# A change to a kernel

A Trainium2 kernel in raw Bass. Each change is traced through the code before it is run; then its result is given, and at the end why.

## The inputs

From the reference program:

~~~python
D_MODEL = 2048
BATCH = 1
SEQ = 256
DEPTH = 1
N_META = 16
EPS = 1e-6
HG_HEADS = 8
HG_KDIM = 128
HG_VDIM = 128
HG_WIDTH_K = HG_HEADS * HG_KDIM
HG_WIDTH_V = HG_HEADS * HG_VDIM
HG_CHUNK = 64
AT_HEADS = 8
AT_HDIM = 128
AT_WIDTH = AT_HEADS * AT_HDIM
IDX_HEADS = 16
IDX_HDIM = 64
IDX_TOPK_MAX = 256
Q_BLOCK = 128
D_FF = 5632
CONV_W = 3
IN_SIZES = (HG_WIDTH_K, HG_WIDTH_K, HG_WIDTH_V, HG_WIDTH_V,
            AT_WIDTH, AT_WIDTH, AT_WIDTH,
            IDX_HEADS * IDX_HDIM, IDX_HDIM, IDX_HEADS,
            D_MODEL, D_MODEL)
D_IN = sum(IN_SIZES)
kernel_name = "hgrn2_dsa_gated_hybrid_block"
_drawn_inputs = setup_inputs
def setup_inputs(seed: int = 0) -> dict:
    key = jax.random.key(seed)
    ks = jax.random.split(key, 20)
    nrm = jax.random.normal
    f32 = jnp.float32
    def gain(k, shape):
        return 1.0 + 0.02 * nrm(k, shape, f32)
    return {
        "x": nrm(ks[0], (BATCH, SEQ, D_MODEL), f32),
        "meta_tokens": nrm(ks[1], (N_META, D_MODEL), f32),
        "attn_norm_w": gain(ks[2], (DEPTH, D_MODEL)),
        "w_in": nrm(ks[3], (DEPTH, D_MODEL, D_IN), f32) * D_MODEL ** -0.5,
        "hgrn_lb_logits": 0.5 * nrm(ks[4], (DEPTH + 1, HG_WIDTH_K), f32),
        "hgrn_norm_w": gain(ks[5], (DEPTH, HG_VDIM)),
        "idx_k_norm_w": gain(ks[6], (DEPTH, IDX_HDIM)),
        "w_branch_hgrn": nrm(ks[7], (DEPTH, HG_WIDTH_V, D_MODEL), f32) * HG_WIDTH_V ** -0.5,
        "w_branch_dsa": nrm(ks[8], (DEPTH, AT_WIDTH, D_MODEL), f32) * AT_WIDTH ** -0.5,
        "w_out": nrm(ks[9], (DEPTH, D_MODEL, D_MODEL), f32) * D_MODEL ** -0.5,
        "ffn_norm_w": gain(ks[10], (DEPTH, D_MODEL)),
        "w_ffn_gate": nrm(ks[11], (DEPTH, D_MODEL, D_FF), f32) * D_MODEL ** -0.5,
        "w_ffn_up": nrm(ks[12], (DEPTH, D_MODEL, D_FF), f32) * D_MODEL ** -0.5,
        "ffn_conv_w": nrm(ks[13], (DEPTH, CONV_W, D_FF), f32) * CONV_W ** -0.5,
        "ffn_conv_b": 0.01 * nrm(ks[14], (DEPTH, D_FF), f32),
        "w_ffn_down": nrm(ks[15], (DEPTH, D_FF, D_MODEL), f32) * D_FF ** -0.5,
        "final_norm_w": gain(ks[16], (D_MODEL,)),
    }
def setup_inputs(seed=0):
    import zlib
    import numpy as np
    out = dict(_drawn_inputs(seed))
    spreads = {}
    factors = {'attn_norm_w': 2.87,
     'hgrn_lb_logits': 2.773,
     'hgrn_norm_w': 6.902,
     'idx_k_norm_w': 3.861,
     'ffn_norm_w': 3.937,
     'ffn_conv_b': 28.5,
     'final_norm_w': 8.42}
    for name, (base, spread) in spreads.items():
        noise = np.random.default_rng([zlib.crc32(name.encode()), seed]).standard_normal(out[name].shape)
        drawn = base * np.exp(spread * noise) if base else spread * noise
        out[name] = __import__('jax').numpy.asarray(drawn.astype(out[name].dtype))
    for name, factor in factors.items():
        out[name] = (out[name] * factor).astype(out[name].dtype)
    return out
~~~

## The kernel

This version passes the check below. Parts that the changes do not touch are left out, as marked.

~~~python
from contextlib import ExitStack
import concourse.bass as bass
from concourse import mybir
F32 = mybir.dt.float32
F32R = mybir.dt.float32r
ACT = mybir.ActivationFunctionType
ALU = mybir.AluOpType
AX = mybir.AxisListType
ds = bass.ds
P = 128
D = 2048
KT = D // P
META, SEQ = 16, 256
T = META + SEQ
T0 = META - 2
TQ = T - T0
HEADS = 8
# ... lines 18 to 20 left out
CH = 16
NC = T // CH
# ... lines 23 to 32 left out
U_GATE = U_QFI + 24
U_ATT = U_GATE + 32
U_G = U_ATT + 24
U_MERGE = U_G + 8
# ... lines 37 to 42 left out
C_HQ, C_HG, C_AQ, C_IQ, C_IK, C_IW, C_GA, C_GB = 0, 3072, 4096, 7168, 8192, 8256, 8272, 10320
# ... lines 44 to 46 left out
V_C2, V_FIN, V_C = 0, 44, 60
UPDATE_BANKS = (3, 4, 6, 7)
ZB = HEADS * T * 4
class Steps:
    def __init__(self, sem):
        self.sem, self.base, self.per, self.i, self.j = sem, 0, 0, None, 0
# ... lines 53 to 59 left out
    def link(self, eng, ins):
        ins.then_inc(self.sem, 1)
        self.j += 1
        eng.wait_ge(self.sem, self.value())
def hybrid_block(nc, x, meta_tokens, attn_norm_w, w_in, hgrn_lb_logits, hgrn_norm_w, idx_k_norm_w,
# ... lines 65 to 67 left out
    with ctx:
# ... lines 69 to 71 left out
        def at(name, offset, shape, dt=F32):
            size = 4
            for n in shape[1:]:
                size *= n
            assert offset + size <= SLAB, (name, offset + size)
            return nc.alloc_sbuf_tensor_at(name, shape, dt, offset=ORIGIN + offset, align_bytes=8)
# ... lines 78 to 87 left out
        R = [133120 + ZB * j for j in range(9)]
        BIAS = R[8]
        STG = BIAS + 2304
        CON = STG + 4112
# ... lines 92 to 97 left out
        band = at("band", R[3], [P, HEADS, T])
        band_rows = at("band_rows", R[6], [CH, HEADS, T])
# ... lines 100 to 110 left out
        diff = [at(f"diff{a}", R[5] + 2176 * a, [P, 2 * NC, CH]) for a in range(2)]
        pairs = [at(f"pairs{a}", R[5] + 4352 + 2176 * a, [P, 2 * NC, CH]) for a in range(2)]
        z_att = at("z_att", R[4], [P, 24, T])
# ... lines 114 to 120 stand in the diff
        qkv_st = at("qkv_st", STG, [P, 3, T])
        probs = at("probs", R[7], [P, 2, T])
        v_keys = at("v_keys", R[7] + 2176, [P, 3, P])
# ... lines 124 to 127 left out
        ya_hi = at("ya_hi", R[4], [P, HEADS, TQ], F32R)
        ya_lo = at("ya_lo", R[5], [P, HEADS, TQ], F32R)
# ... lines 130 to 132 left out
        yh_hi = at("yh_hi", R[0], [P, HEADS, TQ], F32R)
        yh_lo = at("yh_lo", R[1], [P, HEADS, TQ], F32R)
        gates = [at(f"gates{a}", R[6] + 2064 * a, [P, 2, TQ]) for a in range(4)]
        h_res = at("h_res", R[0], [P, KT, TQ])
        x_st = [at(f"x_st{a}", R[3] + 3072 * a, [P, 3, 256]) for a in range(2)]
        h_sq = at("h_sq", R[7], [P, TQ])
        ssq = at("ssq", R[7] + 1032, [P, TQ])
# ... lines 140 to 144 left out
        f_sq = [at(f"f_sq{a}", R[0] + 16512 + 2048 * a, [P, 2, SEQ]) for a in range(8)]
        f_rs = at("f_rs", R[0] + 16512 + 16384, [P, SEQ])
# ... lines 147 to 150 left out
        ones = at("ones", CON + 512, [P, P])
# ... lines 152 to 154 left out
        vec_c = at("vec_c", CON + 1888, [P, V_C])
        eps = at("eps", CON + 2144, [P, 1])
        spare = at("spare", CON + 2152, [P, 6])
# ... lines 158 to 162 left out
        ps = [ctx.enter_context(nc.psum_tensor(f"ps{i}", [P, 512], F32)) for i in range(8)]
        gate_spill = nc.dram_tensor("gate_spill", (P, 2 * KT, TQ), F32).ap()
        def sem(name):
            return ctx.enter_context(nc.semaphore(name))
        landed = [sem("landed0"), sem("landed1")]
        hi_ready = sem("hi_ready")
        lo_ready = sem("lo_ready")
        projected = sem("projected")
        z_free = sem("z_free")
        gates_free = sem("gates_free")
        merge_free = sem("merge_free")
# ... lines 174 to 210 left out
        band_taken = sem("band_taken")
# ... lines 212 to 216 left out
        spilled = [sem("spilled0"), sem("spilled1")]
        band_zeroed = sem("band_zeroed")
        band_spread = sem("band_spread")
        pads_zeroed = sem("pads_zeroed")
        staged = sem("staged")
        turned = sem("turned")
        tok_copied = sem("tok_copied")
        step_done = sem("step_done")
        state_ready = sem("state_ready")
# ... lines 226 to 236 left out
        ya_ready = sem("ya_ready")
# ... lines 238 to 245 left out
        yh_ready = sem("yh_ready")
# ... lines 247 to 254 left out
        ssq_ready = sem("ssq_ready")
        ssq_sum = sem("ssq_sum")
# ... lines 257 to 260 left out
        conv_ready = sem("conv_ready")
        silu_ready = sem("silu_ready")
        hid_ready = sem("hid_ready")
# ... lines 264 to 270 stand in the diff
        f_turned = sem("f_turned")
        f_copied = sem("f_copied")
        stored = sem("stored")
# ... lines 274 to 276 left out
        w_cols = w_in[0].rearrange("(k p) n -> p k n", p=P)
# ... lines 278 to 288 left out
        def _(sp):
            sp.dma_start(x_tok[0][0:META, :], meta_tokens).then_inc(x_in[0], 16)
            for t in range(2):
                sp.dma_start(x_tok[1 + t][:], x_rows[:, t, :]).then_inc(x_in[1 + t], 16)
# ... lines 293 to 296 left out
            for tile, row, src, n in rows:
                sp.dma_start(vec_rows[row:row + n, tile, :],
                             src.rearrange("a (r c) -> (a r) c", c=P)).then_inc(vec_in, 16)
# ... lines 300 to 304 left out
            def load(p, slot, source, guarded=True):
                if guarded:
                    sp.wait_ge(lo_ready, 2 * p - 2)
                sp.dma_start(raw[slot][:], source).then_inc(landed[slot], 16)
            def columns(first, count, source, c0):
                with sp.Fori(0, count // 2) as i:
                    for b in range(2):
                        load(2 * i + (first + b), (first + b) % 2, source[:, :, ds(512 * i + (c0 + 256 * b), 256)])
            load(0, 0, w_cols[:, :, C_IQ:C_IQ + 256], False)
            load(1, 1, w_cols[:, :, C_IQ + 256:C_IQ + 512], False)
            columns(2, 2, w_cols, C_IQ + 512)
            p = U_KI // 2
            sp.wait_ge(lo_ready, 2 * p - 2)
            for c, src, n in ((0, C_IK, 64), (64, C_IK, 64), (128, C_IW, 16)):
# ... lines 319 to 325 stand in the diff
                    p = U_MERGE // 2 + b
                    sp.wait_ge(lo_ready, 4 * i + (2 * p - 2))
                    for branch, src in ((0, bh_cols), (1, bd_cols)):
                        sp.dma_start(raw_b[p % 2][:, branch, :, :], src[:, :, ds(512 * i + 256 * b, 256)])\
                          .then_inc(landed[p % 2], 16)
            columns(U_OUT // 2, 8, wo_cols, 0)
            for half, (u_ff, u_down) in enumerate(((U_FF, U_DOWN), (U_FF2, U_DOWN2))):
                with sp.Fori(0, FH // 2) as i:
# ... lines 334 to 336 left out
                def down(p, slot, row):
                    sp.wait_ge(lo_ready, 2 * p - 2)
                    sp.dma_start(raw_d[slot], wd_rows[:, row, :]).then_inc(landed[slot], 16)
                first = u_down // 2
# ... lines 341 to 344 left out
            for j in range(4):
                for t in range(2):
                    sp.wait_ge(f_copied, 2 * j + t + 1)
                    cols = slice(512 * j, 512 * j + 512)
                    sp.dma_start(out[0, P * t:P * t + P, cols], out_tok[:, t, cols]).then_inc(stored, 16)
            sp.wait_ge(stored, 8 * 16)
        @block.gpsimd
        def _(pool):
            steps = Steps(pool_step)
            for tile in (ident, bias2, onehot):
                pool.memset(tile[:], 0.0).then_inc(pool_step, 1)
            pool.memset(ones[:], 1.0).then_inc(consts, 1)
# ... lines 357 to 379 left out
            for t in range(2):
                pool.wait_ge(chosen, t + 1)
                pool.affine_select(out=bias[:, t, :], in_=bias[:, t, :], compare_op=ALU.is_ge, fill=-BIG,
# ... lines 383 to 390 stand in the diff
            pool.wait_ge(prep_done, 4)
            def stage(c, slot):
# ... lines 393 to 398 stand in the diff
                pool.tensor_copy(a_st[slot][:], band[:, :, tok]).then_inc(staged, 1)
            for c in range(2):
                stage(c, c)
            with pool.Fori(1, 8) as i:
# ... lines 403 to 405 left out
            pool.wait_ge(step_done, 2 * (NC - 1) - 2)
# ... lines 407 to 411 left out
            pool.wait_ge(step_done, 2 * NC)
# ... lines 413 to 417 left out
            def gate_pair(n, slot):
                pool.dma_start(gates[slot][:], gate_spill[:, :, :].rearrange("p (g k) t -> p g k t", g=2)
                               [:, :, n, :]).then_inc(gate_in[slot], 16)
# ... lines 421 to 429 left out
            def x_panel(slot, cols):
                pool.dma_start(x_st[slot][:, 1:3, :], x_rows[:, :, cols]).then_inc(x_st_in[slot], 16)
                pool.dma_start(x_st[slot][0:META, 0, :], meta_tokens[:, cols]).then_inc(x_st_in[slot], 16)
# ... lines 433 to 444 stand in the diff
                x_panel(b, slice(256 * b, 256 * b + 256))
            with pool.Fori(0, 3) as i:
                steps.enter(i, 8)
                for b in range(2):
                    pool.wait_ge(xt_turned, 4 * i + (2 * b + 2))
                    x_panel(b, ds(512 * i + (512 + 256 * b), 256))
                    for a in range(2):
# ... lines 452 to 465 stand in the diff
            def products(acc, s, ks, mov_hi, mov_lo, wk=None, first=0, last=KT - 1):
                for k in ks:
                    mm(acc, w_hi[s][:, k, :], mov_hi(k), start=(k == first), stop=False)
                    mm(acc, w_hi[s][:, k, :], mov_lo(k), start=False, stop=False)
                    ins = mm(acc, w_lo[s][:, k, :], mov_hi(k), start=False, stop=(k == last))
                return ins
            def tokens(t0, hi=u_hi, lo=u_lo, end=T):
                return lambda k: hi[:, k, t0:end], lambda k: lo[:, k, t0:end]
            def project(n, s, bank, t0, parts=((0, KT),), between=()):
                pe.wait_ge(lo_ready, n + 1)
                for q, (a, b) in enumerate(parts):
                    ins = products(ps[bank][:, 0:T - t0], s, range(a, b), *tokens(t0))
                    if q == len(parts) - 1:
                        ins.then_inc(projected, 1)
# ... lines 480 to 488 left out
            def first_units(n, ks):
                for k in ks:
                    pe.wait_ge(lo_ready, n + 1)
                    pe.wait_ge(ul_ready, k + 1)
                    ins = products(ps[n][:, 0:TQ], n, (k,), *tokens(T0))
                    if k == KT - 1:
                        ins.then_inc(projected, 1)
            beside = {9: (0, 0, 4), 10: (0, 4, 5), 11: (0, 5, 6), 12: (0, 6, 7), 13: (0, 7, 8), 14: (1, 0, 4),
                      15: (1, 4, 8)}
            for k in range(KT):
                if k >= 6:
                    pe.wait_ge(ul_ready, k - 5)
                bank, cols = ps[2 + k % 6], slice(P * k, P * k + P)
# ... lines 502 to 516 left out
            def key_squares():
                pe.wait_ge(key_sq, 1)
                mm(ps[2][:, 0:T], ones[:], k_sq[:], start=True, stop=True).then_inc(key_sum, 1)
# ... lines 520 to 544 left out
            with pe.Fori(0, 4) as i:
                for u in range(8):
# ... lines 547 to 549 left out
                    if u == 0:
                        pe.wait_ge(band_taken, i + 1)
                    for s in (2 * u, 2 * u + 1):
                        pe.wait_ge(pair_ready, 16 * i + (s + 1))
                        for a in range(2):
                            o = ps[2 + a][0:CH, 0:T].rearrange("p (c t) -> p c t", t=CH)[:, :, s:CH]
# ... lines 556 to 573 stand in the diff
                    ins = mm(o[:, CH * j:CH * j + CH], state[:, h0 + j, :], q_st[slot][:, h0 + j, :],
                             start=False, stop=True, skip_group_check=True)
                if update:
                    for j in range(4):
                        tok = slice(32 * j, 32 * j + CH)
                        ins = mm(ps[UPDATE_BANKS[j]][:, 0:P], kv_tok[tok, 0, :], kv_tok[tok, 1, :],
                                 start=True, stop=True)
                ins.then_inc(step_done, 1)
# ... lines 582 to 586 left out
            with pe.Fori(0, 2) as i:
                for u in range(12):
                    n = U_ATT + u
                    pe.wait_ge(z_free, 12 * i + (n - 32 + 1))
                    cuts, jobs = [0], []
                    for j, (t_turn, t_step) in enumerate(when[u % 3]):
                        kk, slot, h0, st = half_chunk(i, 4 * (u // 3) + u % 3 + j)
                        cuts += [t_turn, t_step]
                        jobs += [lambda a=(slot, h0, st): turn(*a), lambda a=(kk, slot, h0, st): step(*a)]
# ... lines 596 to 604 stand in the diff
                    pe.wait_ge(o_std, h - 5)
                mm(ps[2 + h % 6][:, 0:TQ], ones[:], o_sq[:, h, :], start=True, stop=True).then_inc(o_sum, 1)
            pe.wait_ge(o_std, HEADS)
            with pe.Fori(0, 2) as i:
                for u in range(4):
# ... lines 610 to 627 left out
                    def values(i=i, u=u):
                        pe.wait_ge(p_copied, 8 * i + 2 * (u + 1))
                        pe.wait_ge(ya_ready, 4 * i + (u + 1))
                        mm(ps[2][:, 0:TQ], v_keys[0:CH, 0, :], p_meta[:], start=True, stop=False)
                        mm(ps[2][:, 2:TQ], v_keys[:, 1, :], p_keys[:, 0, :], start=False, stop=False)
                        mm(ps[2][:, 2:TQ], v_keys[:, 2, :], p_keys[:, 1, :], start=False, stop=True)\
                            .then_inc(pv_done, 1)
# ... lines 635 to 656 stand in the diff
                for u in range(4):
                    n = U_OUT + u
                    if u % 2 == 0:
                        pe.wait_ge(x_st_in[u // 2], 32 * i + 32)
                    pe.wait_ge(out_free, 4 * i + (u + 1))
                    bank = 4 + u % 2
                    for t in range(2):
                        nc.tensor.transpose(ps[bank][:, META + P * t:META + P * t + P],
                                            x_st[u // 2][:, 1 + t, P * (u % 2):P * (u % 2) + P], ident[:])
                    nc.tensor.transpose(ps[bank][:, 0:META], x_st[u // 2][0:META, 0, P * (u % 2):P * (u % 2) + P],
                                        ident[0:META, 0:META]).then_inc(xt_turned, 1)
                    pe.wait_ge(lo_ready, 4 * i + (n + 1))
                    for k in range(KT):
                        if u == 0 and k >= 14:
                            pe.wait_ge(m_ready, k + 1)
# ... lines 672 to 678 stand in the diff
                    ins = products(ps[4 * half + u][:, 0:cols], (u_ff + u) % 4, ks, *tokens(t0, m_hi, m_lo, TQ))
                    if ks[-1] == KT - 1:
                        ins.then_inc(projected, 1)
                if half == 0:
                    pe.wait_ge(out_free, 18)
                    pe.wait_ge(lo_ready, u_ff + 3)
                    for k in range(KT):
# ... lines 686 to 688 left out
                    pe.wait_ge(lo_ready, u_ff + 4)
# ... lines 690 to 692 left out
                with pe.Fori(1 - half, FH // 2) as i:
                    for u in range(4):
                        pe.wait_ge(lo_ready, 4 * i + (u_ff + u + 1))
                        pe.wait_ge(ff_taken, 4 * i + (2 * FH * half + u + 1))
                        gate_up(u, range(KT))
                def down(n, s, u, tile, half=half):
                    pe.wait_ge(lo_ready, n + 1)
                    first = isinstance(tile, int) and tile == 0
# ... lines 701 to 712 left out
                    ins.then_inc(projected, 1)
# ... lines 714 to 718 left out
                down(u_down + 1, (u_down + 1) % 4, 1, 0)
                pe.wait_ge(hidl_ready, FH * (half + 1))
                with pe.Fori(0, 5) as i:
# ... lines 722 to 736 stand in the diff
                                                  h_res[:, k, 2 + P * t:2 + P * t + P], ident[:])
                    ins.then_inc(f_turned, 1)
        @block.scalar
        def _(act):
# ... lines 741 to 743 left out
            def round_unit(n, m, landed_at):
                if m > 3:
                    act.wait_ge(projected, n - 3)
# ... lines 747 to 779 left out
            activation(spare[:, 0:1], eps[:], ACT.Sqrt).then_inc(gates_free, 2)
            activation(spare[:, 1:2], eps[:], ACT.Copy).then_inc(relu_done, 4)
# ... lines 782 to 789 left out
            activation(x_tok[2][:], x_tok[2][:], ACT.Copy, scale=rstat[:, 2:3]).then_inc(x_normed, 1)
# ... lines 791 to 831 left out
            def gate_unit(i, u, split):
# ... lines 833 to 847 left out
                if u >= 2:
                    act.wait_ge(spilled[b], 64 * i + 16 * (u // 2))
                act.wait_ge(projected, 8 * i + (U_GATE + u + 1))
                activation(gate_st[b][:], ps[(U_GATE + u) % 2][:, 0:TQ], ACT.Copy).then_inc(gates_free, 1)
                act.wait_ge(gates_free, 8 * i + (u + 3))
                act.dma_start(gate_spill[:, ds(8 * i + u, 1), :].rearrange("p a t -> p (a t)"), gate_st[b][:])\
                    .then_inc(spilled[b], 16)
                if u == 7:
# ... lines 856 to 867 stand in the diff
            def att_unit(i, u, split):
                k = 4 * (u // 3) + u % 3
                if u % 3 == 2:
                    copy_tok(16 * i + k)
                    split()
                    copy_tok(16 * i + (k + 1))
                else:
# ... lines 875 to 886 stand in the diff
                act.wait_ge(o_sum, h + 1)
                activation(o_rs[:, h, :], ps[2 + h % 6][:, 0:TQ], ACT.Sqrt, bias=eps[:], scale=1.0 / P)\
                    .then_inc(o_std, 1)
            def head_unit(i, u, split):
                h1 = 4 * i + (u + 1)
                act.wait_ge(v_turned, h1)
                activation(v_keys[0:CH, 0, :], ps[6][0:CH, 0:P], ACT.Copy).then_inc(v_copied, 1)
                activation(v_keys[:, 1:3, :], ps[6][:, P:3 * P].rearrange("p (a b) -> p a b", a=2), ACT.Copy)\
# ... lines 895 to 903 left out
                activation(p_keys[:].rearrange("p a b -> p (a b)"), ps[6][:], ACT.Copy).then_inc(p_copied, 1)
                activation(p_meta[:], ps[7][0:CH, 0:TQ], ACT.Copy).then_inc(p_copied, 1)
# ... lines 906 to 910 left out
            act.wait_ge(z_free, U_MERGE - 32 + 2)
            for h in range(HEADS + 1):
                if h < HEADS:
                    activation(z_g[:, h, :], z_g[:, h, :], ACT.Silu).then_inc(g_ready, 1)
                if h:
                    act.wait_ge(o_gated, h)
                    activation(yh_hi[:, h - 1, :], z_v[:, h - 1, T0:T], ACT.Copy).then_inc(yh_hi_ready, 1)
# ... lines 918 to 927 left out
            def out_unit(i, u, split):
                act.wait_ge(xt_turned, 4 * i + (u + 1))
                settle()
                activation(h_res[:, ds(4 * i + u, 1), :].rearrange("p a t -> p (a t)"), ps[4 + u % 2][:, T0:T],
                           ACT.Copy).then_inc(xt_ready, 1)
                split()
            loop(U_OUT, 4, 4, out_unit, early=1)
            act.wait_ge(ssq_sum, 1)
            activation(h_rs[:], ps[6][:, 0:TQ], ACT.Sqrt, bias=eps[:], scale=1.0 / D).then_inc(h_std, 1)
            for k in range(KT):
                act.wait_ge(u2_ready, k + 1)
                activation(m_hi[:, k, :], u_tmp[k % 4][:], ACT.Copy).then_inc(u2h_ready, 1)
# ... lines 940 to 956 left out
            for b in range(8):
                act.wait_ge(down_added, 8 + b + 1)
                act_in = h_res[:].rearrange("p (g u) t -> p u g t", u=2)[:, b // 4, 2 * (b % 4):2 * (b % 4) + 2, 2:TQ]
                activation(f_sq[b][:], act_in, ACT.Square).then_inc(f_sq_ready, 1)
            act.wait_ge(f_sum, 1)
            activation(f_rs[:], ps[0][:, 0:SEQ], ACT.Sqrt, bias=eps[:], scale=1.0 / D).then_inc(f_std, 1)
            for j in range(4):
                for t in range(2):
                    act.wait_ge(f_turned, 2 * j + t + 1)
                    activation(out_tok[:, t, 512 * j:512 * j + 512], ps[2 * j + t][:], ACT.Copy).then_inc(f_copied, 1)
        @block.vector
        def _(dve):
            v = nc.vector
            steps = Steps(dve_step)
            link = lambda ins: steps.link(dve, ins)
            def rest(n, m):
                dve.wait_ge(hi_ready, n + 1)
                v.tensor_tensor(w_lo[m % 4][:], raw[(m // 2) % 2][:, :, P * (m % 2):P * (m % 2) + P],
                                w_hi[m % 4][:].bitcast(F32), ALU.subtract).then_inc(lo_ready, 1)
# ... lines 976 to 1028 left out
            v.tensor_scalar(iw_tok[:].rearrange("p a b -> p (a b)"), ps[6][:, 0:32],
                            (IDXH ** -0.5) * (64 ** -0.5), None, ALU.mult).then_inc(key_ready, 1)
            ahead(9, 9)
            dve.wait_ge(key_ready, 2)
            with dve.Fori(0, 4) as i:
                for u in range(4):
# ... lines 1035 to 1037 left out
                    for t in range(2):
                        ins = v.scalar_tensor_tensor(score[t][:], relu[u % 2][t][:],
# ... lines 1040 to 1042 left out
                    dve.wait_ge(projected, 4 * i + (m + 1))
# ... lines 1044 to 1049 left out
            for u in range(8):
# ... lines 1051 to 1053 left out
                if u < 4:
                    top_keys(u // 2, 4)
                    if u % 2:
                        t = u // 2
                        link(v.tensor_scalar(bias[:, t, :], score[t][:], TAKEN, BIG, ALU.is_equal, ALU.mult))
                        v.tensor_scalar(bias[:, t, :], bias[:, t, :], -BIG, None, ALU.add).then_inc(chosen, 1)
# ... lines 1060 to 1072 left out
                dve.wait_ge(projected, m + 1)
# ... lines 1074 to 1082 left out
            with dve.Fori(0, 4) as i:
                steps.enter(i, 17)
                for u in range(8):
# ... lines 1086 to 1088 left out
                    for s in (2 * u, 2 * u + 1):
# ... lines 1090 to 1095 left out
                        v.tensor_tensor(pairs[s % 2][:, :, s:CH], diff[s % 2][:, :, s:CH],
                                        zf(z_q, i)[:, :, s:CH], ALU.mult).then_inc(pair_ready, 1)
# ... lines 1098 to 1107 left out
                v.tensor_tensor(zf(z_q, i), zf(z_q, i), diff[0][:], ALU.mult)
                dve.wait_ge(prep_x, 2 * i + 2)
                v.tensor_tensor(zf(z_k, i), zf(z_k, i), diff[1][:], ALU.mult).then_inc(prep_done, 1)
                dve.wait_ge(prep_done, i + 1)
                dve.wait_ge(band_used, 16 * i + 16)
                for a in range(2):
                    ins = v.tensor_copy(band_rows[:, ds(2 * i + a, 1), :].rearrange("p a t -> p (a t)"),
                                        ps[2 + a][0:CH, 0:T])
# ... lines 1116 to 1125 stand in the diff
                s = state[:, h0:h0 + 4, :]
                link(v.tensor_tensor(s, s, decay[:, h0:h0 + 4, ds(c, 1)].to_broadcast([P, 4, P]), ALU.mult))
                for j in range(4):
                    ins = v.tensor_tensor(state[:, h0 + j, :], ps[UPDATE_BANKS[j]][:, 0:P], state[:, h0 + j, :], ALU.add)
                ins.then_inc(state_ready, 1)
            with dve.Fori(0, 2) as i:
                steps.enter(i, 16)
                for u in range(12):
                    m = U_ATT + u
                    k = 4 * (u // 3) + u % 3
                    ahead(12 * i + m, m)
                    advance(16 * i + k, 8 * i + k // 2, 4 * (k % 2))
                    dve.wait_ge(projected, 12 * i + (m + 1))
                    v.tensor_copy(z_att[:, ds(12 * i + u, 1), :].rearrange("p a t -> p (a t)"), ps[m % 2][:, 0:T])\
                        .then_inc(z_free, 1)
# ... lines 1141 to 1148 stand in the diff
            for h in range(4):
                dve.wait_ge(o_std, h + 1)
                v.reciprocal(o_rs[:, h, :], o_rs[:, h, :]).then_inc(o_rsqrt, 1)
# ... lines 1152 to 1154 left out
            with dve.Fori(0, 2) as i:
                steps.enter(i, 16)
                for u in range(4):
# ... lines 1158 to 1165 left out
                    v.tensor_scalar(stat[:, 0:3], stat[:, 0:3], -1.0, None, ALU.mult).then_inc(max_ready, 1)
# ... lines 1167 to 1172 left out
                    v.tensor_scalar(probs2[:], probs2[:], stat[0:2, 10:11], None, ALU.mult).then_inc(p_ready, 1)
# ... lines 1174 to 1179 left out
                    dve.wait_ge(projected, 4 * i + (m + 1))
# ... lines 1181 to 1183 left out
                    v.tensor_tensor(ya_lo[:, h, :].rearrange("p a t -> p (a t)"), ps[2][:, 0:TQ],
                                    ya_hi[:, h, :].rearrange("p a t -> p (a t)").bitcast(F32), ALU.subtract)\
                        .then_inc(ya_ready, 1)
            steps.leave(2)
            dve.wait_ge(o_normed, HEADS)
            for h in range(HEADS + 1):
                if h < HEADS:
                    o = z_v[:, h, T0:T]
                    dve.wait_ge(g_ready, h + 1)
                    v.tensor_tensor(o, o, z_g[:, h, :], ALU.mult).then_inc(o_gated, 1)
                if h:
                    dve.wait_ge(yh_hi_ready, h)
                    v.tensor_tensor(yh_lo[:, h - 1, :], z_v[:, h - 1, T0:T], yh_hi[:, h - 1, :].bitcast(F32),
                                    ALU.subtract).then_inc(yh_ready, 1)
            ahead(U_MERGE, U_MERGE)
            with dve.Fori(0, 4) as i:
                for u in range(4):
                    m = U_MERGE + u
                    dve.wait_ge(projected, 4 * i + (m + 1))
                    dve.wait_ge(gate_sig, 4 * i + (u + 1))
                    bank = 2 * (u % 2)
                    v.tensor_tensor(gates[u][:, 0, :], ps[bank][:, 0:TQ], gates[u][:, 0, :], ALU.mult)
                    v.tensor_tensor(gates[u][:, 1, :], ps[bank + 1][:, 0:TQ], gates[u][:, 1, :], ALU.mult)\
                        .then_inc(merge_free, 1)
                    dve.wait_ge(merge_free, 4 * i + (u + 3))
# ... lines 1209 to 1216 left out
            with dve.Fori(0, 4) as i:
                for u in range(4):
                    m = U_OUT + u
                    dve.wait_ge(projected, 4 * i + (m + 1))
                    dve.wait_ge(xt_ready, 4 * i + (u + 1))
                    h = h_res[:, ds(4 * i + u, 1), :].rearrange("p a t -> p (a t)")
                    v.tensor_tensor(h, ps[u % 2][:, 0:TQ], h, ALU.add).then_inc(out_free, 1)
# ... lines 1224 to 1227 left out
            for k in range(KT + 2):
                if k >= 4 and k < KT:
                    dve.wait_ge(u2l_ready, k - 3)
                if k < KT:
                    v.scalar_tensor_tensor(u_tmp[k % 4][:], h_res[:, k, :], vec_a[:, V_FFN + k:V_FFN + k + 1], h_rs[:],
                                           ALU.mult, ALU.mult).then_inc(u2_ready, 1)
# ... lines 1234 to 1237 left out
            for half, (u_ff, u_down) in enumerate(((U_FF, U_DOWN), (U_FF2, U_DOWN2))):
                if half == 1:
                    ahead(u_ff, u_ff)
                with dve.Fori(0, FH // 2) as i:
# ... lines 1242 to 1248 left out
                    for u in range(4):
# ... lines 1250 to 1252 left out
                        dve.wait_ge(projected, 4 * i + (m + 1))
                        if u < 2:
                            tap = lambda vec, c: vec[:, ds(2 * i + (c + FH * half + u), 1)]
                            c = conv[u][:]
                            bank = ps[4 * half + u]
# ... lines 1258 to 1262 left out
                        else:
                            c = conv[u - 2][:]
                            dve.wait_ge(silu_ready, 2 * i + (FH * half + u - 1))
                            v.tensor_tensor(c, ps[4 * half + u][:, 0:SEQ], c, ALU.mult).then_inc(ff_taken, 1)
# ... lines 1267 to 1275 left out
                for b in range(8):
                    if b == 4:
                        ahead(u_down + FH - 1, u_down + FH - 1)
                    if b % 4 == 0:
                        dve.wait_ge(projected, u_down + FH - 1 + b // 4)
                    h = h_res[:].rearrange("p (g u) t -> p u g t", u=2)[:, b // 4, 2 * (b % 4):2 * (b % 4) + 2, 2:TQ]
# ... lines 1282 to 1289 stand in the diff
        'w_branch_hgrn', 'w_branch_dsa', 'w_out', 'ffn_norm_w', 'w_ffn_gate', 'w_ffn_up',
        'ffn_conv_w', 'ffn_conv_b', 'w_ffn_down', 'final_norm_w']
def kernel(**inputs):
# ... lines 1293 to 1305 left out
~~~

## The check

Each version is built for the chip and then run in the instruction-level simulator with its race detector on. The run must end, and the outputs must be finite and agree with the reference within bounds. A version can fail by a data race, a semaphore race, a deadlock, NaN or inf, wrong values, a read of memory that it has not written, or a refusal by the build. The simulator fills memory that was never written with NaN and refuses most reads of bytes that still belong to an earlier tile. The race detector takes semaphore waits and drains, with what follows from them, as order. Queue order serves between TensorE's matmuls and transposes, except in the row-tile case below; on another engine it does not order a compute instruction's write after an earlier compute instruction's read, whatever the distance. It also counts as data races, when nothing orders them, two engines on one PSUM bank and 32-partition quadrant, reads included; two matmuls from different row tiles of one tiling mode into one bank and quadrant; and two Pool instructions in which different Q7 cores both read or both write the same 16 partitions, the cores being counted from each operand's start partition. A wait on an engine's compute instruction covers its earlier compute instructions. Most reads of SBUF or PSUM bytes last written under another tensor's name are refused, padding included.

## Change 1, to the kernel above

~~~diff
--- before.py
+++ after.py
@@ -114,7 +114,8 @@
         state = at("state", R[7], [P, HEADS, P])
         kv_tok = at("kv_tok", R[7] + 4096, [P, 2, P])
         iq_st = [at(f"iq_st{a}", STG + 1024 * a, [P, SEQ]) for a in range(2)]
-        gate_st = [at(f"gate_st{a}", STG + 1032 * a, [P, TQ]) for a in range(2)]
+        gate_st = [at(f"gate_st{a}", R[7] + 5120 + 1032 * a, [P, TQ]) for a in range(2)]
+        kv_tok2 = at("kv_tok2", R[7] + 7184, [P, 2, P])
         kv_st = [at(f"kv_st{a}", STG + 2048 * a, [P, 2, HEADS, 32]) for a in range(2)]
         q_st = [at(f"q_st{a}", R[7] + 5120 + 1024 * a, [P, HEADS, CH]) for a in range(2)]
         a_st = [at(f"a_st{a}", R[7] + 5632 + 1024 * a, [P, HEADS, CH]) for a in range(2)]
@@ -264,7 +265,8 @@
         hidh_ready = sem("hidh_ready")
         hidl_ready = sem("hidl_ready")
         f_sq_ready = sem("f_sq_ready")
-        f_half = sem("f_half")
+        f_rs_ready = sem("f_rs_ready")
+        f_pool_ready = sem("f_pool_ready")
         f_sum = sem("f_sum")
         f_std = sem("f_std")
         f_ready = sem("f_ready")
@@ -319,7 +321,15 @@
                 sp.dma_start(raw[p % 2][:, :, c:c + n], w_cols[:, :, src:src + n]).then_inc(landed[p % 2], 16)
             columns(U_QFI // 2, 12, w_cols, C_HQ)
             columns(U_GATE // 2, 16, w_cols, C_GA)
-            columns(U_ATT // 2, 12, w_cols, C_AQ)
+            for b in range(2):
+                load(U_ATT // 2 + b, (U_ATT // 2 + b) % 2, w_cols[:, :, C_AQ + 256 * b:C_AQ + 256 * b + 256])
+            sp.wait_ge(band_zeroed, 1)
+            sp.wait_ge(band_taken, 5)
+            for j in range(4):
+                sp.dma_start(band[32 * j:32 * j + CH, :, :].rearrange("s (a j) t -> s j a t", j=4)[:, j, :, :],
+                             band_rows[:].rearrange("s (a j) t -> s j a t", j=4)[:, j, :, :])\
+                    .then_inc(band_spread, 16)
+            columns(U_ATT // 2 + 2, 10, w_cols, C_AQ + 512)
             columns(U_G // 2, 4, w_cols, C_HG)
             with sp.Fori(0, 4) as i:
                 for b in range(2):
@@ -383,8 +393,6 @@
                                    base=META + P * t, pattern=[[-1, T]], channel_multiplier=1)\
                     .then_inc(bias_ready, 1)
             pool.memset(band[:], 0.0).then_inc(band_zeroed, 1)
-            pool.wait_ge(spilled[0], 16 * 16)
-            pool.wait_ge(spilled[1], 16 * 16)
             for tile in kv_st:
                 pool.memset(tile[:], 0.0).then_inc(pads_zeroed, 1)
             pool.wait_ge(pads_zeroed, 2)
@@ -393,6 +401,9 @@
                 tok = ds(c * CH, CH)
                 pool.tensor_copy(kv_st[slot][:, 0, :, 0:CH], z_k[:, :, tok]).then_inc(staged, 1)
                 pool.tensor_copy(kv_st[slot][:, 1, :, 0:CH], z_v[:, :, tok]).then_inc(staged, 1)
+                if isinstance(c, int) and c == 0:
+                    pool.wait_ge(spilled[0], 16 * 16)
+                    pool.wait_ge(spilled[1], 16 * 16)
                 pool.tensor_copy(q_st[slot][:], z_q[:, :, tok]).then_inc(staged, 1)
                 if isinstance(c, int) and c == 0:
                     pool.wait_ge(band_spread, 64)
@@ -433,12 +444,12 @@
             def squares(n, tile, last=False):
                 pool.wait_ge(out_free, n + 3)
                 src = h_res[:, tile, :].rearrange("p a t -> p (a t)")
-                steps.link(pool, pool.tensor_tensor(h_sq[:], src, src, ALU.mult))
-                ins = pool.tensor_tensor(ssq[:], ssq[:], h_sq[:], ALU.add)
+                ins = pool.tensor_tensor(h_sq[:], src, src, ALU.mult)
                 if last:
                     ins.then_inc(ssq_ready, 1)
                 else:
                     steps.link(pool, ins)
+                    steps.link(pool, pool.tensor_tensor(ssq[:], ssq[:], h_sq[:], ALU.add))
             pool.wait_ge(o_gated, HEADS)
             steps.link(pool, pool.memset(ssq[:], 0.0))
             for b in range(2):
@@ -452,14 +463,14 @@
                         squares(4 * i + (2 * b + a), ds(4 * i + (2 * b + a), 1))
             steps.leave(3)
             for n in range(12, 16):
+                if n == 15:
+                    pool.tensor_copy(spare[:, 5:6], ssq[:, 0:1]).then_inc(ssq_ready, 1)
                 squares(n, slice(n, n + 1), n == 15)
-            pool.wait_ge(f_sq_ready, 1)
-            for b in range(1, 4):
-                pool.wait_ge(f_sq_ready, b + 1)
-                ins = pool.tensor_tensor(f_sq[0][:], f_sq[0][:], f_sq[b][:], ALU.add)
-                if b < 3:
-                    steps.link(pool, ins)
-            ins.then_inc(f_half, 1)
+            pool.wait_ge(f_rs_ready, 1)
+            for k in range(12, KT):
+                steps.link(pool, pool.tensor_scalar(h_res[:, k, 2:TQ], h_res[:, k, 2:TQ],
+                                                    vec_c[:, V_FIN + k:V_FIN + k + 1], None, ALU.mult))
+                pool.tensor_tensor(h_res[:, k, 2:TQ], h_res[:, k, 2:TQ], f_rs[:], ALU.mult).then_inc(f_pool_ready, 1)
         @block.tensor
         def _(pe):
             mm = nc.tensor.matmul
@@ -556,18 +567,18 @@
                             r = pairs[s % 2][:, NC * a:NC * a + NC, s:CH]
                             ins = mm(o, onehot[:, 15 - s:31 - s], r, start=(s == 0), stop=(s == CH - 1))
                         ins.then_inc(band_used, 1)
-            def turn(slot, h0, st):
+            def turn(slot, h0, st, col=0):
                 pe.wait_ge(staged, st - 2)
                 pe.wait_ge(band_taken, 5)
                 for n in range(2):
-                    ins = nc.tensor.transpose(ps[2][:, P * n:P * n + P],
+                    ins = nc.tensor.transpose(ps[2][:, P * (n + col):P * (n + col) + P],
                                               kv_st[slot][:, n, h0:h0 + 4, :].rearrange("p h t -> p (h t)"), ident[:])
                 ins.then_inc(turned, 1)
-            def step(k, slot, h0, st, update=True):
+            def step(k, slot, h0, st, update=True, kv_tok=kv_tok, o_bank=5):
                 pe.wait_ge(staged, st)
                 pe.wait_ge(tok_copied, k + 1)
-                pe.wait_ge(state_ready, k + 2)
-                o = ps[5][:, 0:4 * CH]
+                pe.wait_ge(state_ready, min(k, 32) + 2 if isinstance(k, int) else k + 2)
+                o = ps[o_bank][:, 0:4 * CH]
                 mm(o, kv_tok[:, 1, :], a_st[slot][:, h0:h0 + 4, :].rearrange("p h t -> p (h t)"),
                    start=True, stop=False, skip_group_check=True)
                 for j in range(4):
@@ -596,9 +607,10 @@
                     if cuts[-1] < KT:
                         cuts.append(KT)
                     project(12 * i + n, n % 4, n % 2, 0, tuple(zip(cuts, cuts[1:])), jobs)
-            for k in (32, 33):
-                turn(0, 4 * (k % 2), 4 * NC)
-                step(k, 0, 4 * (k % 2), 4 * NC, False)
+            turn(0, 0, 4 * NC)
+            turn(0, 4, 4 * NC, 2)
+            step(32, 0, 0, 4 * NC, False)
+            step(33, 0, 4, 4 * NC, False, kv_tok2, 3)
             pe.wait_ge(o_sq_ready, 2)
             for h in range(HEADS):
                 if h >= 6:
@@ -635,22 +647,40 @@
                     n = U_G + u
                     pe.wait_ge(z_free, 4 * i + (n - 32 + 1))
                     project(4 * i + n, n % 4, n % 2, T0, ((0, 13), (13, KT)), (turn_p, values))
+            def attention_part(n, u):
+                products(ps[2 * (u % 2) + 1][:, 0:TQ], n % 4, range(8, 15), lambda k: ya_hi[:, k - 8, :],
+                         lambda k: ya_lo[:, k - 8, :], first=8)
+                if n == U_MERGE:
+                    pe.wait_ge(ya_ready, 9)
+                products(ps[2 * (u % 2) + 1][:, 0:TQ], n % 4, (15,), lambda k: ya_hi[:, k - 8, :],
+                         lambda k: ya_lo[:, k - 8, :], first=8)
+            def hgrn_part(n, u):
+                for k in range(8):
+                    if n == U_MERGE:
+                        pe.wait_ge(yh_ready, k + 1)
+                    ins = products(ps[2 * (u % 2)][:, 0:TQ], n % 4, (k,), lambda k: yh_hi[:, k, :],
+                                   lambda k: yh_lo[:, k, :], last=7)
+                ins.then_inc(projected, 1)
             pe.wait_ge(z_free, U_MERGE - 32 + 2)
-            pe.wait_ge(ya_ready, 9)
-            with pe.Fori(0, 4) as i:
+            pe.wait_ge(ya_ready, 8)
+            pe.wait_ge(lo_ready, U_MERGE + 1)
+            attention_part(U_MERGE, 0)
+            pe.wait_ge(lo_ready, U_MERGE + 2)
+            attention_part(U_MERGE + 1, 1)
+            hgrn_part(U_MERGE, 0)
+            hgrn_part(U_MERGE + 1, 1)
+            for n in (U_MERGE + 2, U_MERGE + 3):
+                pe.wait_ge(lo_ready, n + 1)
+                pe.wait_ge(merge_free, n - U_MERGE + 1)
+                attention_part(n, n - U_MERGE)
+                hgrn_part(n, n - U_MERGE)
+            with pe.Fori(0, 3) as i:
                 for u in range(4):
-                    n = U_MERGE + u
+                    n = U_MERGE + 4 + u
                     pe.wait_ge(lo_ready, 4 * i + (n + 1))
-                    pe.wait_ge(merge_free, 4 * i + (u + 1))
-                    s, bank = n % 4, 2 * (u % 2)
-                    products(ps[bank + 1][:, 0:TQ], s, range(8, 16), lambda k: ya_hi[:, k - 8, :],
-                             lambda k: ya_lo[:, k - 8, :], first=8, last=15)
-                    for k in range(8):
-                        if u == 0:
-                            pe.wait_ge(yh_ready, k + 1)
-                        ins = products(ps[bank][:, 0:TQ], s, (k,), lambda k: yh_hi[:, k, :],
-                                       lambda k: yh_lo[:, k, :], last=7)
-                    ins.then_inc(projected, 1)
+                    pe.wait_ge(merge_free, 4 * i + (u + 5))
+                    attention_part(n, u)
+                    hgrn_part(n, u)
             pe.wait_ge(merge_free, 17)
             pe.wait_ge(m_ready, 14)
             with pe.Fori(0, 4) as i:
@@ -672,7 +702,9 @@
                         ins = products(ps[u % 2][:, 0:TQ], n % 4, (k,), lambda k: m_hi[:, k, :], lambda k: m_lo[:, k, :])
                     ins.then_inc(projected, 1)
             pe.wait_ge(ssq_ready, 1)
-            mm(ps[6][:, 0:TQ], ones[:], ssq[:], start=True, stop=True).then_inc(ssq_sum, 1)
+            mm(ps[6][:, 0:TQ], ones[:], ssq[:], start=True, stop=False)
+            pe.wait_ge(ssq_ready, 2)
+            mm(ps[6][:, 0:TQ], ones[:], h_sq[:], start=False, stop=True).then_inc(ssq_sum, 1)
             for half, (u_ff, u_down) in enumerate(((U_FF, U_DOWN), (U_FF2, U_DOWN2))):
                 def gate_up(u, ks, half=half, u_ff=u_ff):
                     t0, cols = (0, TQ) if u < 2 else (2, SEQ)
@@ -722,15 +754,16 @@
                     for u in range(4):
                         n = u_down + 2 + u
                         down(4 * i + n, n % 4, u % 2, 4 * i + (2 + 2 * (u // 2)))
-            pe.wait_ge(f_half, 1)
-            for b in (0, 4, 5, 6, 7):
-                if b:
-                    pe.wait_ge(f_sq_ready, b + 1)
+            for b in range(8):
+                pe.wait_ge(f_sq_ready, b + 1)
                 for a in range(2):
                     ins = mm(ps[0][:, 0:SEQ], ones[:], f_sq[b][:, a, :], start=(b + a == 0), stop=(b + a == 8))
             ins.then_inc(f_sum, 1)
             for j in range(4):
-                pe.wait_ge(f_ready, 4 * (j + 1))
+                if j < 3:
+                    pe.wait_ge(f_ready, 4 * (j + 1))
+                else:
+                    pe.wait_ge(f_pool_ready, 4)
                 for t in range(2):
                     for k in range(4 * j, 4 * j + 4):
                         ins = nc.tensor.transpose(ps[2 * j + t][:, P * (k % 4):P * (k % 4) + P],
@@ -856,12 +889,6 @@
                     for q in range(2):
                         act.wait_ge(spilled[q], 64 * i + 64)
             loop(U_GATE, 8, 4, gate_unit)
-            act.wait_ge(band_zeroed, 1)
-            act.wait_ge(band_taken, 5)
-            for j in range(4):
-                act.dma_start(band[32 * j:32 * j + CH, :, :].rearrange("s (a j) t -> s j a t", j=4)[:, j, :, :],
-                              band_rows[:].rearrange("s (a j) t -> s j a t", j=4)[:, j, :, :])\
-                    .then_inc(band_spread, 16)
             def copy_tok(k):
                 act.wait_ge(turned, k + 1)
                 activation(kv_tok[:].rearrange("p a b -> p (a b)"), ps[2][:, 0:2 * P], ACT.Copy).then_inc(tok_copied, 1)
@@ -875,12 +902,14 @@
                     split()
                     copy_tok(16 * i + k)
             loop(U_ATT, 12, 2, att_unit)
+            edge = T - CH
+            copy_tok(32)
+            act.wait_ge(turned, 34)
+            activation(kv_tok2[:].rearrange("p a b -> p (a b)"), ps[2][:, 2 * P:4 * P], ACT.Copy)\
+                .then_inc(tok_copied, 1)
             act.wait_ge(staged, 4 * NC)
             act.wait_ge(state_ready, 2 * (NC - 1) + 2)
-            edge = T - CH
-            copy_tok(32)
             activation(o_sq[:, :, 0:edge - T0], z_v[:, :, T0:edge], ACT.Square).then_inc(o_sq_ready, 1)
-            copy_tok(33)
             act.wait_ge(state_ready, 2 * NC + 2)
             activation(o_sq[:, :, edge - T0:TQ], z_v[:, :, edge:T], ACT.Square).then_inc(o_sq_ready, 1)
             for h in range(HEADS):
@@ -1116,10 +1145,10 @@
                 ins.then_inc(band_taken, 1)
             steps.leave(4)
             v.memset(state[:], 0.0).then_inc(state_ready, 2)
-            def advance(k, c, h0, update=True):
+            def advance(k, c, h0, update=True, o_bank=5):
                 dve.wait_ge(step_done, k + 1)
                 o = v.tensor_copy(z_v[:, h0:h0 + 4, ds(c * CH, CH)],
-                                  ps[5][:, 0:4 * CH].rearrange("p (h t) -> p h t", h=4))
+                                  ps[o_bank][:, 0:4 * CH].rearrange("p (h t) -> p h t", h=4))
                 if not update:
                     o.then_inc(state_ready, 1)
                     return
@@ -1141,8 +1170,8 @@
                     if u % 3 == 2:
                         advance(16 * i + k + 1, 8 * i + (k + 1) // 2, 4 * ((k + 1) % 2))
             steps.leave(2)
-            for k in (32, 33):
-                advance(k, 16, 4 * (k % 2), False)
+            advance(32, 16, 0, False)
+            advance(33, 16, 4, False, 3)
             dve.wait_ge(bias_ready, 2)
             link(v.memset(stat[:], 1.0))
             v.memset(stat[:, 3:4], 0.0).then_inc(ya_ready, 1)
@@ -1282,8 +1311,9 @@
                     bank = ps[(b + 4 * (half + 1)) % 8]
                     v.tensor_tensor(h, bank[:].rearrange("p (g t) -> p g t", g=2), h, ALU.add).then_inc(down_added, 1)
             dve.wait_ge(f_std, 1)
-            link(v.reciprocal(f_rs[:], f_rs[:]))
-            for k in range(KT):
+            v.reciprocal(f_rs[:], f_rs[:]).then_inc(f_rs_ready, 1)
+            dve.wait_ge(f_rs_ready, 1)
+            for k in range(12):
                 v.scalar_tensor_tensor(h_res[:, k, 2:TQ], h_res[:, k, 2:TQ], vec_c[:, V_FIN + k:V_FIN + k + 1],
                                        f_rs[:], ALU.mult, ALU.mult).then_inc(f_ready, 1)
 _INS = ['x', 'meta_tokens', 'attn_norm_w', 'w_in', 'hgrn_lb_logits', 'hgrn_norm_w', 'idx_k_norm_w',
~~~

### Trace

1. The diff, hunk by hunk.
- Tiles: `gate_st` moves from `STG` to `R[7] + 5120`; `kv_tok2` is new at `R[7] + 7184`.
- Semaphores: `f_half` goes; `f_rs_ready` and `f_pool_ready` come.
- SP: two attention loads, then the four band DMAs into `band`, then `columns(U_ATT // 2 + 2, 10, ...)`.
- Pool: the `spilled` waits move from before the `kv_st` memsets to before the first `q_st` copy.
- Pool: `squares` no longer adds its last square into `ssq`; a copy to `spare[:, 5:6]` raises `ssq_ready`. The `f_sq` sums become final scaling of `h_res` tiles 12..15.
- PE: `turn` gains `col`; `step` gains `kv_tok`, `o_bank` and a capped `state_ready` wait; the tail for 32 and 33 is reordered.
- PE: the merge is split into `attention_part` and `hgrn_part`, the first four units peeled. `ssq` and `h_sq` are summed by two matmuls; the final sum takes all eight `f_sq`.
- ACT: the band DMAs leave; copies 32 and 33 run back to back, the second into `kv_tok2`.
- DVE: `advance(33, ...)` reads `ps[3]`; the final scaling stops at k = 11.

2. Space in `R[7]`. `ZB` is 8 * 272 * 4 = 8704 bytes. `state` takes 0..4096, `kv_tok` 4096..5120, `gate_st` 5120 + 2 * 1032 = 7184, `kv_tok2` 7184..8208. All fit. `gate_st` overlaps `q_st` and `a_st` (5120..7168). Does Pool write `q_st` before the spills end? There are 32 gate units, 16 per buffer, so each `spilled` ends at 256, and `stage(0, 0)` waits for 16 * 16 on both before its `q_st` copy; `a_st` and all later stages follow that wait. Closed. Other users of these bytes during the gate phase could stand in the omitted declarations.

3. `kv_st` at `STG` no longer shares bytes with `gate_st`. It still shares with `iq_st`, but Pool has waited for `chosen` 2, which DVE raises after all the index scores exist. Closed as far as the printed lines go.

4. SP and the band. Can its new waits deadlock? Loads `U_ATT // 2` and `U_ATT // 2 + 1` supply units `U_ATT`..`U_ATT + 3`. `band_taken` 5 needs DVE to end its gate loop. With four weight slots and `act.wait_ge(projected, n - 3)`, rounding unit `U_ATT + 4` needs unit `U_ATT` projected, so nothing beyond these four is needed inside the gate loop. PE can project `U_ATT` from loaded weights. The remaining ten loads start at `C_AQ + 512`, with the same slot parity. The DMAs wait for `band_zeroed` 1 and `band_taken` 5, and Pool waits for `band_spread` 64 = 4 * 16. No cycle and no stale read.

5. ACT lost its own waits on `band_zeroed` and `band_taken`. Its next `kv_tok` write waits for `turned`, and `turn` itself waits for `band_taken` 5. Closed by that transitive order.

6. Tail, state and output banks. `step(32, ...)` waits for `state_ready` 34, and so does `step(33, ...)` with `min(33, 32) + 2`. The memset gives 2 and updates 0..31 give 32, so 34 covers DVE's last read of `ps[3]` in `advance(31)`. Step 33 may then write `ps[3]` while DVE reads `ps[5]` for 32. Different banks; closed.

7. Tail, the two turns. The printed order is `turn(0, 0, 4 * NC)`, `turn(0, 4, 4 * NC, 2)`, `step(32, ...)`, `step(33, ...)`. Each turn makes two transposes and then `ins.then_inc(turned, 1)`. Turns 0..31 bring `turned` to 32, turn 32 to 33, turn 33 to 34.

The first tail turn writes `ps[2][:, 0:256]`, the second `ps[2][:, 256:512]`. `ps[2]` is [P, 512] F32, 2048 bytes per partition: one bank. Column separation therefore gives no bank separation.

ACT runs `copy_tok(32)`: `act.wait_ge(turned, k + 1)` waits for 33, then reads `ps[2][:, 0:2 * P]` on all 128 partitions. Only after it stands `act.wait_ge(turned, 34)`.

Does anything hold the second turn until that copy ends? Its waits are `pe.wait_ge(staged, st - 2)` with st = 4 * NC and `pe.wait_ge(band_taken, 5)`. Both were passed with the same values by the first tail turn. Neither mentions `tok_copied`. The wait for `tok_copied` 33 is in `step(32, ...)`, which now follows the second turn on PE.

In the loop the order differs: `turn` k, `step` k with `tok_copied` k + 1, `turn` k + 1, so each copy ended before the next turn. The old tail kept that too. The new tail drops it.

8. So, once `turned` reaches 33, ACT reads bank 2 in all four quadrants while PE may write bank 2 in all four quadrants. The Trainium skill's PSUM page states that TensorE writing against a ScalarE read in one bank and quadrant collides even at disjoint columns, and that software must guard by bank and quadrant. No path orders copy 32 against turn 33 in either direction: `turned` 34 is awaited only by the later copy, and `tok_copied` 33 only by the later step. The check counts this as a data race. It does not depend on a loop bound or an omitted line.

9. Merge. `ya_ready` gets 1 from the memset and 8 from the heads; 8 covers heads 0..6, tiles k = 8..14, and k = 15 waits for 9. Peeled units 2 and 3 wait for `merge_free` 3 and 4, and the loop begins at 5, the counts of the old loop. `hgrn_part(U_MERGE)` touches `ps[2]` after `ya_ready` 9, when DVE has read it. Closed.

10. Norm sums. `spare` is copied after the linked `ssq` adds, so `ssq_ready` 1 covers `ssq`. The last square of tile 15 goes to `h_sq`, rewritten after the linked add that read it; `ssq_ready` 2 precedes the second matmul. The sum is complete. At the end `start` holds at b + a = 0 and `stop` at b = 7, a = 1.

11. Final scaling. DVE takes k 0..11 and Pool 12..15, both after `f_rs_ready`; the Pool product is linked before the second multiply. The reciprocal follows `f_std`, itself after all squares have read `h_res`. PE waits for `f_pool_ready` 4 for j = 3. Operands are in SBUF, legal for Pool. Closed.

12. Weighing. Steps 2 to 6 and 9 to 11 give no fault in the printed lines. The fault is step 7: PE's second tail turn and ACT's `copy_tok(32)` meet in `ps[2]` with no order between them. The missing order holds on every schedule, and the detector sees ordering, not luck of timing. The forecast is a PSUM bank conflict, reported as a data race.

Verdict before the run: it fails with a data race (chance of passing: 4 in 100).

### Result

The version failed with a data race.

~~~text
PsumBankConflict: PSUM bank conflict (core 0): Activation READ(ps2) and the earlier PE WRITE(ps2) both use PSUM bank 2, partitions 0-31, and nothing orders them: the earlier instruction is PE instruction #4890 and engine Activation is only synchronized with PE instructions through #4888.
Prior Instruction I-3554 :  PE Matmult out=[dt.float32@ps2_set+384:[[512, 128], [1, 128]]] in=[dt.float32@ident_149_set:[[128, 128], [1, 128]], dt.float32@kv_st0_99_set+384:[[512, 128], [1, 128]]] start_tensor_calc=True stop_tensor_calc=True is_transpose=True tile_size=(128, 128) tile_position=(0, 0)  update:S[turned]++1
Current Instruction I-6595 : ACT Activation wait:S[turned]>=33 out=[dt.float32@kv_tok_93_set:[[256, 128], [1, 256]]] in=[dt.float32@ps2_set:[[512, 128], [1, 256]], 0, 1, 0] func=ActivationFunctionType.Copy  update:S[tok_copied]++1
~~~

## Trying a fix

Step 7 of the trace already found this fault. PE #4890 is the last transpose of `turn(0, 4, 4 * NC, 2)`, writing `ps2` from byte 384 of kv slice onward in columns 384..511; the ACT Copy waiting for `turned` 33 is `copy_tok(32)`. The second turn must await `tok_copied` 33.

~~~diff
--- before.py
+++ after.py
@@ -609,4 +609,5 @@
                     project(12 * i + n, n % 4, n % 2, 0, tuple(zip(cuts, cuts[1:])), jobs)
             turn(0, 0, 4 * NC)
+            pe.wait_ge(tok_copied, 33)
             turn(0, 4, 4 * NC, 2)
             step(32, 0, 0, 4 * NC, False)
~~~

Copies 0 to 32 bring `tok_copied` to 33, and copy 32 needs only `turned` 33, so the new wait can end and puts ACT's read before PE's write in bank 2. Copy 33 keeps `kv_tok2` and may still overlap step 32, which writes bank 5. `o_sq_ready` 2 guards the next writes to bank 2. The remaining risk is a hidden fault later, in the peeled merge or the final scaling, where some lines are left out. Chance of passing: 82 in 100.

The patched version passed the check.

The run confirms, in the simulator only, that waiting for `tok_copied` 33 before the second tail turn cures the fault. It gives up the overlap of that turn with copy 32; copy 33 may still overlap step 32. Two phrases need correcting. "from byte 384 of kv slice": `ps2_set+384` counts FP32 elements of the output, hence byte 1536. "must await": a separate PSUM bank, with its own guard, could also serve.

## Why change 1 failed

The deciding rule is that one PSUM bank and quadrant serves one engine at a time. It is in the check's terms and in the Trainium skill's PSUM page, which measures a TensorE write against a ScalarE read colliding even at disjoint columns, so a chip is harmed whenever the two overlap (not run). Before the change, `step` 32 stood between the tail turns, and its wait on `tok_copied` protected the bank.

The trace in hindsight. One sentence is found false: step 9 says that `hgrn_part(U_MERGE)` touches `ps[2]`, but with u = 0 it writes `ps[2 * (u % 2)]`, which is `ps[0]`. It is `hgrn_part(U_MERGE + 1, 1)` that writes `ps[2]`; it too stands after the wait for `ya_ready` 9, so the step's conclusion holds. Steps 7 and 8 decided the case, and they hold. The pass of the patched version settles, in the simulator, the doubts of steps 2 to 6 and 9 to 11, among them the omitted users of the `R[7]` and `STG` bytes that steps 2 and 3 left open. Step 7's account of the loop order leans partly on omitted lines, but the verdict needs only the printed tail. The trace named no second fault, and the run showed none.

To carry over. When work is reordered, check that any two accesses by different engines to one PSUM bank and quadrant, reads included, are still ordered one way or the other; separate columns do not separate them. Here either the read of the first result waits for the second write too, or the second write waits for the read.
